# A change to a kernel

A Trainium2 kernel in Tile. Each change is traced through the code before it is run; then its result is given, and at the end why.

## The inputs

From the reference program:

~~~python
D_MODEL = 1024
BATCH = 1
SEQ = 256
DEPTH = 2
GRID_W = 64
CTX_LEN = 256
N_MIXERS = 2
N_RET_LAYERS = (DEPTH + 1) // 2
N_DIFF_LAYERS = DEPTH // 2
RET_HEADS = 4
RET_DK = D_MODEL // RET_HEADS
RET_DV = 2 * RET_DK
RET_CHUNK = 128
RET_IN = 2 * RET_HEADS * RET_DK + 3 * RET_HEADS * RET_DV
DIFF_HEADS = 8
DIFF_D = D_MODEL // (2 * DIFF_HEADS)
DIFF_Q_BLOCK = 128
FFN_HIDDEN = ((8 * D_MODEL // 3 + 127) // 128) * 128
CONV_W = 3
ROPE_BASE = 10000.0
EPS = 1e-6
DEPTH_2 = 1
HEAD_DIM = 64
N_HEADS_A = 8
N_HEADS_B = 8
D_A = N_HEADS_A * HEAD_DIM
D_B = N_HEADS_B * HEAD_DIM
N_IDX_HEADS = 8
IDX_DIM = 64
D_RNN = 512
N_RNN_BLOCKS = 8
RNN_BLOCK = D_RNN // N_RNN_BLOCKS
CONV_WIDTH = 4
LRU_C = 8.0
D_FF = 4 * D_MODEL
MOBA_BLOCK = 256
MOBA_TOPK = 3
DSA_MAX_TOPK = 256
Q_BLOCK = 128
N_BUCKETS = 32
MAX_DISTANCE = 128
N_BRANCHES = 3
N_ATTN_HEADS = N_HEADS_A + N_HEADS_B
NEG = -1e30
D_IN = sum(IN_SPLITS)
IN_OFFSETS = tuple(int(o) for o in np.cumsum(IN_SPLITS)[:-1])
def setup_inputs(seed=0):
    out = dict(first_inputs(seed))
    for name, value in second_inputs(seed + 1).items():
        if name != "x":
            out[name + "_2"] = value
    return out
def setup_inputs(seed=0):
    import zlib
    import numpy as np
    out = dict(_drawn_inputs(seed))
    spreads = {}
    factors = {'diff_lq1': 2.963,
     'diff_lk1': 4.29,
     'diff_lq2': 2.922,
     'diff_lk2': 3.953,
     'ffn_conv_b': 5.168,
     'b_r_2': 8.0,
     'b_i_2': 4.522}
    for name, (base, spread) in spreads.items():
        noise = np.random.default_rng([zlib.crc32(name.encode()), seed]).standard_normal(out[name].shape)
        drawn = base * np.exp(spread * noise) if base else spread * noise
        out[name] = __import__('jax').numpy.asarray(drawn.astype(out[name].dtype))
    for name, factor in factors.items():
        out[name] = (out[name] * factor).astype(out[name].dtype)
    return out
~~~

## The kernel

This version passes the check below. Parts that the changes do not touch are left out, as marked.

~~~python
# ... lines 1 to 5 stand in the diff
from concourse import mybir
from concourse._compat import with_exitstack
F32 = mybir.dt.float32
F32R = mybir.dt.float32r
F16 = mybir.dt.float16
AF = mybir.ActivationFunctionType
ALU = mybir.AluOpType
AX = mybir.AxisListType
P = 128
D = 1024
KC = 8
# ... lines 17 to 19 left out
LAM_INIT = 0.8 - 0.6 * math.exp(-0.3)
NEG = -1e30
CTX, X = 0, 1
DEBUG = {}
@with_exitstack
def block_kernel(ctx: ExitStack, tc: tile.TileContext, A, out):
    nc = tc.nc
    V, S, G, T = nc.vector, nc.scalar, nc.gpsimd, nc.tensor
    cst = ctx.enter_context(tc.tile_pool(name="cst", bufs=1))
    sp = ctx.enter_context(tc.tile_pool(name="sp", bufs=2))
    psp = ctx.enter_context(tc.tile_pool(name="psp", bufs=2, space=bass.MemoryType.PSUM))
    dp = ctx.enter_context(tc.tile_pool(name="dp", bufs=1, space=bass.MemoryType.DRAM))
# ... lines 32 to 35 left out
    def big(shape, dt=F32):
        return sp.tile(shape, dt, tag="big", bufs=14, name=nm("big"))
    def mid(shape, dt=F32):
        return sp.tile(shape, dt, tag="mid", bufs=4, name=nm("mid"))
    def sml(shape, dt=F32):
        n = 1
        for d in shape[1:]:
            n *= d
        if n <= 256:
            return sp.tile(shape, dt, tag="s1", bufs=5, name=nm("s1"))
        return sp.tile(shape, dt, tag="sml", bufs=4, name=nm("sml"))
    def tiny(shape, dt=F32):
        return sp.tile(shape, dt, tag="tiny", bufs=6, name=nm("tiny"))
    def junk():
        return sp.tile([P, 512], F32, tag="junk", bufs=1, name=nm("junk"))
    def bank():
        return psp.tile([P, 512], F32, tag="ps", bufs=2, name=nm("ps"))
    def nbank():
        return psp.tile([P, 512], F32, tag="nr", bufs=2, name=nm("nr"))
    def abank():
        return psp.tile([P, 512], F32, tag="at", bufs=4, name=nm("at"))
    def const(name, shape, dt=F32, make=None):
        t = cst.tile(shape, dt, name=name) if make is None else make(shape, dt)
        nc.sync.dma_start(t, A[name])
        return t
    def ph_a(shape, dt=F32):
        return sp.tile(shape, dt, tag="ph_a", bufs=1, name=nm("ph_a"))
    def ph_b(shape, dt=F32):
        return sp.tile(shape, dt, tag="ph_b", bufs=1, name=nm("ph_b"))
    def dump(key, ap):
        if key in DEBUG:
# ... lines 67 to 72 stand in the diff
        return st
    def split_w(st, half):
        hl = sp.tile([P, 2, 1024], F32R, tag="hl", bufs=5, name=nm("hl"))
        src = st[:, 1024 * half:1024 * half + 1024]
        S.activation(hl[:, 0, :], src, AF.Copy)
        V.tensor_tensor(hl[:, 1, :], src, f32(hl[:, 0, :]), op=ALU.subtract)
        return hl
    def wchunks(src):
        st = load_w(src)
        return [split_w(st, 0), split_w(st, 1)]
    def mm3(o, lh, ll, rh, rl, start, stop):
# ... lines 84 to 91 stand in the diff
        r = tiny([P, width])
        G.tensor_tensor(r, v, nhalf[:, 0:width], op=ALU.pow)
        return r
    def rms2(halves, n):
        ss = tiny([P, 2])
        for i in range(2):
            S.activation(junk()[:, 0:halves[i].shape[-1]], halves[i], AF.Square, scale=n ** -0.5,
                         accum_out=ss[:, i:i + 1])
# ... lines 100 to 126 stand in the diff
        gb = bg[:, 0, :]
        V.scalar_tensor_tensor(gb, pa, a_ind[:, g:g + 1], gb, op0=ALU.add, op1=ALU.add)
        V.tensor_tensor(gb, gb, bg[:, 1, :], op=ALU.mult)
        pt = nbank()
        for q in range(4):
            T.transpose(pt[:, 128 * q:128 * q + 128], gb[:, 128 * q:128 * q + 128], ident)
        vt = cst.tile([P, 2, 4, 4], F32, name=f"vec{l}{g}")
        V.tensor_copy(vt, pt.rearrange("p (q j r) -> p r j q", q=4, j=4, r=32)[:, 0:2])
        vec[l, g] = vt.rearrange("p s j q -> p s (j q)")
        if g > 0:
            j0 = 0 if g == 1 else 2
            for s in range(2):
                for j in range(2):
                    r = 32 * (j0 + j) + s
                    nc.sync.dma_start(grow[l, g - 1, s:s + 1, 512 * j:512 * j + 512], gb[r:r + 1, :])
    def ada_v(l, g):
        streams = (CTX, X) if l == 0 or g == 0 else (X,)
        pa = nbank()
        for half in range(2):
            acc = big([P, 2, 1024])
            for k in range(KC):
                t = mid([P, 1024])
                nc.sync.dma_start(t, A["ada_w"][(l * 3 + g) * 8 + k][:, 1024 * half:1024 * half + 1024])
                for s in streams:
                    if k == 0:
                        V.tensor_scalar(acc[:, s, :], t, cs[:, k, s:s + 1], None, op0=ALU.mult)
# ... lines 153 to 160 stand in the diff
                    T.matmul(pa[r:r + 32, :], sel[:, s, :], acc[:, s, 512 * j:512 * j + 512],
                             start=(i == 0), stop=(i == len(streams) - 1))
            if half == 0:
                yield
        ada_finish(l, g, pa)
        yield
    def gate_row(l, g, s):
        t = mid([P, D])
# ... lines 169 to 183 stand in the diff
            xn = sml([P, 4, 128])
            xf = xn.rearrange("p q t -> p (q t)")
            src = hs[:, tb, 512 * half:512 * half + 512]
            if half == 0:
                V.tensor_scalar(xf, src, r, None, op0=ALU.mult)
            else:
                S.activation(xf, src, AF.Copy, scale=r)
            pt = bank_of()
# ... lines 192 to 194 left out
    def scale_shift(o, i, k, scale_of, shift_of, on_act):
        if shift_of is None:
            if on_act:
                S.activation(o, i, AF.Copy, scale=scale_of(k))
            else:
                V.tensor_scalar(o, i, scale_of(k), None, op0=ALU.mult)
        elif on_act:
            S.activation(o, i, AF.Identity, bias=shift_of(k), scale=scale_of(k))
        else:
            V.tensor_scalar(o, i, scale_of(k), shift_of(k), op0=ALU.mult, op1=ALU.add)
    def norm_to_T(hs, scale_of, shift_of):
        uh = big([P, KC, 256], F32R)
        ul = big([P, KC, 256], F32R)
        def emit(tb, half, pt, u):
            for q in range(4):
                scale_shift(u[:, q, :], pt[:, 128 * q:128 * q + 128], 4 * half + q, scale_of, shift_of, q % 2 == 1)
            oh = uh[:, 4 * half:4 * half + 4, 128 * tb:128 * tb + 128]
            ol = ul[:, 4 * half:4 * half + 4, 128 * tb:128 * tb + 128]
            S.activation(oh, u, AF.Copy)
            V.tensor_tensor(ol, u, f32(oh), op=ALU.subtract)
        return lambda tb: norm_tb(hs, tb, emit), (uh, ul)
    def mod_T(l, which, s):
        if which == 0:
            v = vec[l, 0]
            return norm_to_T(h[s], lambda k: v[:, s, 8 + k:9 + k], lambda k: v[:, s, k:k + 1])
        v1, v2 = vec[l, 1], vec[l, 2]
        return norm_to_T(h[s], lambda k: v2[:, s, k:k + 1], lambda k: v1[:, s, 8 + k:9 + k])
# ... lines 222 to 229 left out
    SKEW = 4
    def rows_out(*args):
        for _ in rows_gen(*args):
            pass
    def rows_gen(srcs, nk, lhs, done, skew=0):
# ... lines 235 to 241 left out
        for src in srcs:
# ... lines 243 to 251 left out
        done(0, acc[0])
        for k, hl in late:
            step(k, 1, hl)
            yield
        done(1, acc[1])
    def rows_mm3(o, xh, xl, wh, wl, start, stop):
# ... lines 258 to 263 stand in the diff
        for j in range(NPAIR):
            if j % 4 == 0:
                hid.append(big([P, min(4, NPAIR - j), 2, 256], F32R))
# ... lines 267 to 272 stand in the diff
                    cch = (c0, c1)[k // 4]
                    o = 256 * (k % 4) + 128 * part
                    mm3(pv[:, 256 * part:256 * part + 256], cch[:, 0, o:o + 128], cch[:, 1, o:o + 128],
                        uh[:, k, :], ul[:, k, :], k == 0, k == KC - 1)
            t = sml([P, 256])
            V.tensor_scalar(t, pv[:, 256:512], cw[:, 1:2], cw[:, 3:4], op0=ALU.mult, op1=ALU.add)
# ... lines 279 to 282 left out
            S.activation(hd[:, 0, :], t, AF.Copy)
            V.tensor_tensor(hd[:, 1, :], t, f32(hd[:, 0, :]), op=ALU.subtract)
        g_t = gate_row(l, 2, s)
        def done(tb, banks):
            residual(h[s], tb, banks, g_t)
            nxt(tb)
# ... lines 289 to 341 stand in the diff
        S.dma_start(fcw[l], A["ffn_conv"][l])
    e_tab = const("e_tab", [P, 2, 512], F16, ph_b)
# ... lines 344 to 357 stand in the diff
        for _ in range(n):
            while more_ada:
                try:
                    next(more_ada[0])
                    break
                except StopIteration:
                    more_ada.pop(0)
    PSEG = {0: {0: [(0, 0, 0, 512)], 1: [(512, 128, 0, 384)], 2: [(896, 256, 0, 256)], 3: [(1152, 384, 0, 128)]},
            1: {0: [(0, 0, 384, 128), (128, 256, 128, 256)], 1: [(384, 0, 256, 256), (640, 256, 0, 256)],
                2: [(896, 256, 384, 128)], 3: [(1024, 256, 256, 256)]}}
    def pcol(d, jb, qb):
        for (c, p0, m0, w) in PSEG[d][jb]:
# ... lines 370 to 397 stand in the diff
            dump("q0", qk[:, 0])
        gtab = mid([P, 2, 512])
        for d in range(2):
            S.activation(gtab[:, d, :], e_tab[:, d, :], AF.Exp, scale=lg[:, 4 * d + hd:4 * d + hd + 1])
            o = 384 * d
            V.tensor_tensor(gtab[:, d, o:o + 128], gtab[:, d, o:o + 128], tri[:, d, :], op=ALU.mult)
# ... lines 404 to 411 stand in the diff
                pb = bank()
                for k in range(KC):
                    o = 512 * (k % 2)
# ... lines 415 to 426 stand in the diff
                return pp[d][:, part, c:c + w]
            o = 384 * d + c - 896
            return pp[2][:, part, o:o + w]
        for jb in range(4):
            pb = abank()
# ... lines 432 to 435 left out
            for d in range(2):
                for (c, p0, m0, w) in PSEG[d][jb]:
                    t = sml([P, 512])
                    V.scalar_tensor_tensor(t[:, 0:w], pb[:, p0:p0 + w], 1.0 / 16.0,
                                           gtab[:, d, m0:m0 + w], op0=ALU.mult, op1=ALU.mult)
# ... lines 441 to 451 stand in the diff
            for d in range(2):
                js = [(jb, pcol(d, jb, qb)) for jb in range(4) if pcol(d, jb, qb) is not None]
                for i, (jb, c) in enumerate(js):
                    rows_mm3(ob[d], pslice(d, c, 128, 0), pslice(d, c, 128, 1), vh[:, jb, :], vl[:, jb, :],
                             i == 0, i == len(js) - 1)
                S.activation(junk(), ob[d], AF.Square, scale=512 ** -0.5, accum_out=ss[:, d:d + 1])
            v = tiny([P, 2])
            V.tensor_scalar(v, ss, EPS, None, op0=ALU.add)
            r = power(v, 2)
            for d in range(2):
                V.scalar_tensor_tensor(sg[d][:, qb, :], ob[d], r[:, d:d + 1], sg[d][:, qb, :],
                                       op0=ALU.mult, op1=ALU.mult)
            G.tensor_tensor(sg[0][:, qb, :], sg[0][:, qb, :], sg[1][:, qb, :], op=ALU.add)
# ... lines 465 to 471 stand in the diff
        pt = nbank()
        for q in range(4):
            T.transpose(pt[:, 128 * q:128 * q + 128], src[:, 128 * q:128 * q + 128], ident)
        ptv = pt.rearrange("p (q t) -> p q t", q=4)
        k0 = 4 * (hd % 2)
# ... lines 477 to 479 left out
        V.tensor_tensor(ol, ptv, f32(oh), op=ALU.subtract)
    for s in (CTX, X):
        yT_r[s] = ([big([P, 8, 256], F32R) for _ in range(2)], [big([P, 8, 256], F32R) for _ in range(2)])
        for tb in range(2):
            yt = big([P, NH - 1, 512])
            nc.sync.dma_start(yt, yscr[2 * s + tb].rearrange("h p f -> p h f"))
            for hd in range(NH - 1):
                y_feat(s, tb, hd, yt[:, hd, :])
# ... lines 488 to 494 stand in the diff
        h[s] = big([P, 2, D])
        nc.sync.dma_start(h[s], A["ctx" if s == CTX else "x"])
        def done(tb, banks):
            residual(h[s], tb, banks, g_t)
# ... lines 499 to 527 stand in the diff
        uh, ul = u
        for tb in range(2):
            cs_ = slice(128 * tb, 128 * tb + 128)
            pb = bank()
            for k in range(KC):
# ... lines 533 to 538 stand in the diff
        pt = nbank()
        for q in range(4):
            T.transpose(pt[:, 128 * q:128 * q + 128], t[:, 128 * q:128 * q + 128], ident)
        S.activation(dst[:, :, pos:pos + 128], pt.rearrange("p (q t) -> p q t", q=4), AF.Copy)
    def evac_k_ctx(g):
# ... lines 544 to 550 stand in the diff
            t = sml([P, 8, 64])
            V.tensor_tensor(t, pb.rearrange("p (s e) -> p s e", s=8),
                            dcos[:, tb:tb + 1, :].to_broadcast([P, 8, 64]), op=ALU.mult)
            t2 = sml([P, 8, 2, 2, 16])
            pv = pb.rearrange("p (s a b e) -> p s a b e", s=8, a=2, b=2)
            sn = dsin[:, tb, :].rearrange("p (a b e) -> p a b e", a=2, b=2)
            for a in range(2):
                for b in range(2):
                    V.tensor_tensor(t2[:, :, a, b, :], pv[:, :, a, 1 - b, :],
                                    sn[:, a:a + 1, b, :].to_broadcast([P, 8, 16]), op=ALU.mult)
# ... lines 561 to 589 stand in the diff
        e, pT = [un[:, 0, :], un[:, 1, :]], un[:, 2, :]
        y, y2 = un[:, 3, 0:128], un[:, 3, 128:256]
# ... lines 592 to 594 left out
        for sb in range(2):
# ... lines 596 to 604 left out
        V.tensor_scalar(e[1], e[1], r2, None, op0=ALU.mult)
        V.scalar_tensor_tensor(e[0], e[0], rz[:, 0:1], e[1], op0=ALU.mult, op1=ALU.add)
        yield
        pt = nbank()
# ... lines 609 to 617 left out
        V.tensor_scalar(v, ss, EPS, None, op0=ALU.add)
# ... lines 619 to 627 left out
    def pipeline(units):
        live = []
        units = list(units)
        while units or live:
            if units:
                live.append(units.pop(0))
            for u in list(live):
                try:
                    next(u)
                except StopIteration:
                    live.remove(u)
            yield
    def weave(*gens):
        gens = [list(g) for g in gens]
        while gens:
            for g in list(gens):
                for _ in range(g[1]):
                    try:
                        next(g[0])
                    except StopIteration:
                        gens.remove(g)
                        break
    def run(gen):
        for _ in gen:
            pass
# ... lines 653 to 675 stand in the diff
    a = bscr[:, :, :]
    for i in range(2):
        nc.sync.dma_start(bias[i], bass.AP(tensor=a.tensor, offset=a.offset + 127 + i * 8 * P * 383,
                                           ap=[[382, P], [P * 383, 8], [1, 256]]))
    def projT(i, evac):
        c0, c1 = wchunks(A["mix_in"][i])
        pb = bank()
        for m in range(2):
            for k in range(KC):
                cch = (c0, c1)[k // 4]
# ... lines 686 to 693 left out
    def projR512(i, dst):
        ch = wchunks(A["mix_in"][i]) + wchunks(A["mix_in"][i + 1])
        for tb in range(2):
# ... lines 697 to 709 left out
    pb = bank()
    for k in range(KC):
        cch, o = kw[k // 4], 256 * (k % 4)
        mm3(pb[:, 0:256], cch[:, 0, o:o + 128], cch[:, 1, o:o + 128], uh[:, k, :], ul[:, k, :], k == 0, k == KC - 1)
    S.activation(kiT, pb[:, 0:256], AF.Copy)
    pb = bank()
    for k in range(KC):
        cch, o = kw[k // 4], 256 * (k % 4) + 128
        mm3(pb[:, 0:256], cch[:, 0, o:o + 128], cch[:, 1, o:o + 128], uh[:, k, :], ul[:, k, :], k == 0, k == KC - 1)
    wiT = sml([P, 256])
    V.tensor_copy(wiT, pb[:, 0:256])
    for tb in range(2):
        pt = bank()
        T.transpose(pt[:, 0:128], wiT[:, 128 * tb:128 * tb + 128], ident)
# ... lines 724 to 730 stand in the diff
    scores = [sml([P, 128 * (qb + 1)]) for qb in range(2)]
    def index_scores():
        for qb in range(2):
            nk = 128 * (qb + 1)
            sc = scores[qb]
            for h2 in range(2):
                for e in range(2):
# ... lines 738 to 744 left out
                    for i in range(2):
                        hd = 4 * h2 + 2 * i + e
# ... lines 747 to 760 left out
        for qb in range(2):
# ... lines 762 to 770 left out
    def attn_unit(br, h2, e, qb):
# ... lines 772 to 779 left out
        pb = abank()
# ... lines 781 to 790 left out
        V.tensor_reduce(mx, lt, axis=AX.X, op=ALU.max)
# ... lines 792 to 798 left out
        pt = nbank()
# ... lines 800 to 809 left out
        for i in range(2):
            c0 = 64 * (4 * h2 + 2 * i + e)
# ... lines 812 to 815 left out
        if e == 1 and qb == 1:
            pov = po.rearrange("p (i t) -> p i t", i=2)
            yh_ = yT[br][:, 0, 2 * h2:2 * h2 + 2, :]
            S.activation(yh_, pov, AF.Copy)
            V.tensor_tensor(yT[br][:, 1, 2 * h2:2 * h2 + 2, :], pov, f32(yh_), op=ALU.subtract)
        yield
    def attention(br):
        yT[br] = big([P, 2, 4, 256], F32R)
# ... lines 824 to 835 stand in the diff
        at, ygl = pr[2][:, 0], pr[2][:, 1]
        yield from projT512(15, xp)
        for b in range(4):
            V.tensor_scalar(xcv[:, b, :], xp[:, b, :], lruc[:, b, 3:4], lruc[:, b, 4:5], op0=ALU.mult, op1=ALU.add)
# ... lines 840 to 844 left out
        for w, dst in ((0, rt), (1, it_)):
# ... lines 846 to 854 left out
        S.activation(flat(rt), flat(rt), AF.Tanh, scale=0.5)
        S.activation(flat(rt), flat(rt), AF.Sqrt, scale=-1.0)
        S.activation(flat(ygl), flat(ygl), AF.Gelu_apprx_tanh)
        yield
        V.scalar_tensor_tensor(flat(rt), flat(at), 1.0, flat(rt), op0=ALU.add, op1=ALU.mult)
        V.scalar_tensor_tensor(flat(it_), flat(it_), 1.0, flat(xcv), op0=ALU.add, op1=ALU.mult)
        V.scalar_tensor_tensor(flat(rt), flat(rt), 0.5, flat(it_), op0=ALU.mult, op1=ALU.mult)
        for b in range(4):
            V.tensor_tensor_scan(xcv[:, b, :], at[:, b, :], rt[:, b, :], 0.0, op0=ALU.mult, op1=ALU.add)
        G.tensor_tensor(flat(xcv), flat(xcv), flat(ygl), op=ALU.mult)
# ... lines 865 to 907 left out
    nf, (uh, ul) = norm_to_T(h[X], lambda k: g2[:, 1, k:k + 1], None)
# ... lines 909 to 929 left out
        c0, c1 = wchunks(A["mlp_up"][i])
        pb = bank()
# ... lines 932 to 955 left out
    res = []
# ... lines 957 to 963 left out
def _pvec(v):
    return v.reshape(-1, P).T
def layout(inp):
    I = {k: np.asarray(v) for k, v in inp.items()}
    f = np.float32
    L = {}
# ... lines 970 to 979 left out
    for l in range(2):
        plan = [[(None, 0), (ng[l, 0], 1)], [(ng[l, 1], 0), (None, 0)], [(ng[l, 2], 1), (ng[l, 3], 0)]]
        for g in range(3):
            for v in range(2):
                gv, one = plan[g][v]
                for j in range(2):
                    for s in range(2):
                        row = 32 * (2 * v + j) + s
                        o = 2048 * g + 1024 * v + 512 * j
                        bg[l * 3 + g, row, 0] = I["ada_b"][l][o:o + 512]
# ... lines 990 to 996 stand in the diff
    perm = np.concatenate([dA, dA + 64])
    for hd in range(NH):
        tiles += _tiles(w, [hd * 256 + perm, 1024 + hd * 256 + perm], 8)
        for o in (2048, 4096, 6144):
            tiles += _tiles(w, [np.arange(o + hd * 512, o + hd * 512 + 512)], 4)
    L["ret_in"] = np.stack(tiles)
    L["ret_out"] = np.stack(_tiles(I["ret_w_out"][0], [np.arange(1024)], 2))
# ... lines 1004 to 1010 left out
    L["e_tab"] = np.stack([np.maximum(m - j, 0), np.maximum(j + 384 - m, 0)], 1).astype(np.float16)
    i = np.arange(P)[None]
    L["tri"] = np.stack([(i >= j), (i <= j)], 1).astype(np.float16)
    sp = np.zeros((P, 12), f)
# ... lines 1015 to 1021 stand in the diff
        up += _tiles(wu, [np.concatenate([np.arange(128 * q, 128 * q + 128), 2816 + np.arange(128 * q, 128 * q + 128)])
                          for q in range(NPAIR)], 8)
        dn += _tiles(I["ffn_w_down"][l], [np.arange(1024)], 2)
        cv.append(np.stack([_pvec(I["ffn_conv_w"][l][t]) for t in range(3)] + [_pvec(I["ffn_conv_b"][l])], 2))
    L["ffn_up"], L["ffn_down"], L["ffn_conv"] = np.stack(up), np.stack(dn), np.stack(cv)
    L["diff_in"] = np.stack(_tiles(I["diff_w_in"][0], _cols(0, 512, 6), 4))
    L["diff_out"] = np.stack(_tiles(I["diff_w_out"][0], [np.arange(1024)], 2))
# ... lines 1029 to 1043 left out
    nf = np.maximum(n, 1).astype(f)
# ... lines 1045 to 1065 left out
    ch = [[_tiles(I[q][0], [c], 4)[0] for q in ("w_pa_2", "w_pb_2", "w_pc_2")] for c in _cols(0, 256, 4)]
    ch = sum(ch, [])
# ... lines 1068 to 1083 left out
    gw = np.zeros((P, 2, 4, P), f)
# ... lines 1085 to 1103 left out
~~~

## The check

Each version is built for the chip and then run in the instruction-level simulator with its race detector on. The run must end, and the outputs must be finite and agree with the reference within bounds. A version can fail by a data race, a semaphore race, a deadlock, NaN or inf, wrong values, a read of memory that it has not written, or a refusal by the build. The simulator fills memory that was never written with NaN and refuses most reads of bytes that still belong to an earlier tile. Tile gives a tile its slot at its first write; tiles of one tag take their slots in the order in which the code first writes them, while other ready work may be reordered; a deadlock over slots is found when the kernel is built.

## Change 1, to the kernel above

~~~diff
--- before.py
+++ after.py
@@ -1,5 +1,5 @@
 import math
-from contextlib import ExitStack
+from contextlib import ExitStack, contextmanager
 import numpy as np
 import concourse.bass as bass
 import concourse.tile as tile
@@ -67,6 +67,18 @@
             nc.sync.dma_start(DEBUG[key], ap)
     def f32(ap):
         return ap.bitcast(F32)
+    @contextmanager
+    def in_order():
+        traced = nc.cur_bb.bb.instructions
+        last = traced[-1] if len(traced) else None
+        yield
+        start = 0 if last is None else next(k for k in reversed(range(len(traced))) if traced[k] is last) + 1
+        prev = {i.engine: i.name for i in traced[:start]}
+        for i in traced[start:]:
+            if i.engine in prev:
+                tc.add_manual_dep(i, prev[i.engine], mybir.DependencyInfo(
+                    mybir.DependencyClass.NoSync, mybir.DependencyReason.DATA), reason="in_order")
+            prev[i.engine] = i.name
     def load_w(src):
         st = sp.tile([P, 2048], F32, tag="st", bufs=2, name=nm("st"))
         nc.sync.dma_start(st, src)
@@ -84,8 +96,8 @@
         T.matmul(o, lh, rh, start=start, stop=False)
         T.matmul(o, lh, rl, start=False, stop=False)
         T.matmul(o, ll, rh, start=False, stop=stop)
+    cc = const("cc", [P, 54])
     ident = const("ident", [P, P])
-    cc = const("cc", [P, 16])
     nhalf = cst.tile([P, 16], F32, name="nhalf")
     V.memset(nhalf, -0.5)
     def power(v, width=1):
@@ -100,27 +112,17 @@
         v = tiny([P, 1])
         V.tensor_scalar(v, ss[:, 0:1], ss[:, 1:2], EPS, op0=ALU.add, op1=ALU.add)
         return power(v)
-    cs = cst.tile([P, 8, 32], F32, name="cs")
-    V.memset(cs, 0.0)
-    S.activation(cs[:, :, 0], cc[:, 0:8], AF.Silu)
-    S.activation(cs[:, :, 1], cc[:, 8:16], AF.Silu)
+    cs = cst.tile([P, 8, 2], F32, name="cs")
+    S.activation(cs.rearrange("p k s -> p s k"), cc[:, 0:16].rearrange("p (s k) -> p s k", s=2), AF.Silu)
+    cs32 = sml([P, 8, 32])
+    V.memset(cs32, 0.0)
+    V.tensor_copy(cs32[:, :, 0:2], cs)
     sel = cst.tile([P, 2, 32], F32, name="sel")
     V.memset(sel, 0.0)
     for i in range(2):
         V.memset(sel[:, i, i:i + 1], 1.0)
     vec = {}
     grow = dp.tile([2, 2, 2, D], F32, name="grow")
-    def ada_steps(l, g, load=load_w):
-        pa = nbank()
-        for k in range(KC):
-            st = load(A["ada_w"][(l * 3 + g) * 8 + k])
-            for j in range(4):
-                T.matmul(pa[32 * j:32 * j + 32, :], cs[:, k, :], st[:, 512 * j:512 * j + 512],
-                         start=(k == 0), stop=(k == KC - 1))
-            if k < KC - 1:
-                yield
-        ada_finish(l, g, pa)
-        yield
     def ada_finish(l, g, pa):
         bg = mid([P, 2, 512])
         nc.sync.dma_start(bg, A["ada_bg"][l * 3 + g])
@@ -153,8 +155,7 @@
                     else:
                         V.scalar_tensor_tensor(acc[:, s, :], t, cs[:, k, s:s + 1], acc[:, s, :],
                                                op0=ALU.mult, op1=ALU.add)
-                if k < KC - 1:
-                    yield
+                yield
             for i, s in enumerate(streams):
                 for j in range(2):
                     r = 32 * (2 * half + j)
@@ -169,15 +170,59 @@
         a = grow[l, g - 1, s, :]
         nc.sync.dma_start(t, bass.AP(tensor=a.tensor, offset=a.offset, ap=[[0, P], [1, D]]))
         return t
-    h = [big([P, 2, D]), big([P, 2, D])]
-    S.dma_start(h[CTX], A["ctx"])
-    S.dma_start(h[X], A["x"])
-    def load_big(src):
-        st = big([P, 2048])
-        nc.sync.dma_start(st, src)
-        return st
-    a_ind = const("ada_ind", [P, 3])
-    first_ada = [load_big(A["ada_w"][k]) for k in range(KC)]
+    lgt = cc[:, 42:54]
+    def softplus_neg(n_cols):
+        z = cst.tile([P, n_cols], F32, name="sp_z")
+        e = cst.tile([P, n_cols], F32, name="sp_e")
+        d = cst.tile([P, n_cols], F32, name="sp_d")
+        q = cst.tile([P, n_cols], F32, name="sp_q")
+        V.tensor_scalar(z, lgt, -1.0, None, op0=ALU.mult)
+        V.tensor_tensor(d, lgt, z, op=ALU.max)
+        S.activation(e, d, AF.Exp, scale=-1.0)
+        V.tensor_scalar(d, e, 2.0, None, op0=ALU.add)
+        V.reciprocal(d, d)
+        V.tensor_tensor(e, e, d, op=ALU.mult)
+        V.tensor_tensor(d, e, e, op=ALU.mult)
+        V.tensor_scalar(q, d, 1.0 / 17.0, 1.0 / 15.0, op0=ALU.mult, op1=ALU.add)
+        for c in (13.0, 11.0, 9.0, 7.0, 5.0, 3.0, 1.0):
+            V.tensor_tensor(q, q, d, op=ALU.mult)
+            V.tensor_scalar(q, q, 1.0 / c, None, op0=ALU.add)
+        V.tensor_tensor(q, q, e, op=ALU.mult)
+        V.tensor_scalar(z, z, 0.0, None, op0=ALU.max)
+        V.scalar_tensor_tensor(q, q, 2.0, z, op0=ALU.mult, op1=ALU.add)
+        return q
+    spl = softplus_neg(12)
+    lg = cst.tile([P, 8], F32, name="lg")
+    V.tensor_scalar(lg, spl[:, 0:8], -1.0, None, op0=ALU.mult)
+    def load_first(half):
+        res = []
+        for i in range(4):
+            st = big([P, 2, 1024])
+            nc.sync.dma_start(st, A["ada_w"][2 * i:2 * i + 2][:, :, 1024 * half:1024 * half + 1024]
+                              .rearrange("k p f -> p k f"))
+            res.append(st)
+        return res
+    def ada_first_mm(pa, ws, i0, i1):
+        for k in range(2 * i0, 2 * i1):
+            for j in range(4):
+                T.matmul(pa[32 * j:32 * j + 32, 0:256], cs32[:, k, :], ws[k // 2][:, k % 2, 256 * j:256 * j + 256],
+                         start=(k == 0), stop=(k == KC - 1))
+    def ada_first(half, pa):
+        sb = sml([P, 256])
+        V.tensor_copy(sb, pa[:, 0:256])
+        pt = nbank()
+        for q in range(2):
+            T.transpose(pt[:, 128 * q:128 * q + 128], sb[:, 128 * q:128 * q + 128], ident)
+        vt = cst.tile([P, 2, 8], F32, name=f"first{half}")
+        b = cc[:, 16 + 8 * half:24 + 8 * half]
+        V.tensor_tensor(vt.rearrange("p s (j q) -> p s j q", j=4),
+                        pt[:, 0:256].rearrange("p (q j r) -> p r j q", q=2, j=4)[:, 0:2],
+                        b.rearrange("p (j q) -> p j q", j=4).unsqueeze(1).to_broadcast([P, 2, 4, 2]), op=ALU.add)
+        if half == 1:
+            V.scalar_tensor_tensor(vt, vt, 1.0, cc[:, 32:40].unsqueeze(1).to_broadcast([P, 2, 8]),
+                                   op0=ALU.add, op1=ALU.mult)
+        return vt
+    h = [None, None]
     def norm_tb(hs, tb, emit, bank_of=nbank):
         r = rms2([hs[:, tb, 0:512], hs[:, tb, 512:1024]], D)
         for half in range(2):
@@ -258,6 +303,13 @@
         T.matmul(o, xh, wh, start=start, stop=False)
         T.matmul(o, xh, wl, start=False, stop=False)
         T.matmul(o, xl, wh, start=False, stop=stop)
+    pending = []
+    def flush(n=100):
+        while pending and n:
+            pending.pop(0)()
+            n -= 1
+    def later(f):
+        return lambda tb: pending.append(lambda: f(tb))
     def ffn(l, s, uT, nxt, skew):
         uh, ul = uT
         hid = []
@@ -267,6 +319,8 @@
             hd = hid[-1][:, j % 4]
             cw = fcw[l][:, j, :]
             c0, c1 = wchunks(A["ffn_up"][l * NPAIR + j])
+            if j in (3, 5):
+                flush(1)
             pv = nbank() if j % 3 == 2 and j > 4 else bank()
             for part in (1, 0):
                 for k in range(KC):
@@ -289,53 +343,117 @@
         rows_out([A["ffn_down"][l * 11 + i] for i in range(11)], NPAIR,
                  lambda k, tb: (hid[k // 4][:, k % 4, 0, 128 * tb:128 * tb + 128],
                                 hid[k // 4][:, k % 4, 1, 128 * tb:128 * tb + 128]), done, skew)
-    raw = [None, None]
-    for s in (CTX, X):
-        raw[s] = big([P, KC, 256])
-        def emit(tb, half, pt, u, s=s):
+    raw = [big([P, KC, 256]), big([P, KC, 256])]
+    def raw_norm(s, tbs=(0, 1)):
+        def emit(tb, half, pt, u):
             o = raw[s][:, 4 * half:4 * half + 4, 128 * tb:128 * tb + 128]
             V.tensor_copy(o, pt.rearrange("p (q t) -> p q t", q=4))
-        for tb in range(2):
+        for tb in tbs:
             norm_tb(h[s], tb, emit, abank)
-    for _ in ada_steps(0, 0, lambda src: first_ada.pop(0)):
-        pass
-    lgt = cst.tile([P, 12], F32, name="lgt")
-    S.dma_start(lgt, A["softplus_in"])
-    def softplus_neg(n_cols):
-        z = cst.tile([P, n_cols], F32, name="sp_z")
-        e = cst.tile([P, n_cols], F32, name="sp_e")
-        d = cst.tile([P, n_cols], F32, name="sp_d")
-        q = cst.tile([P, n_cols], F32, name="sp_q")
-        V.tensor_scalar(z, lgt, -1.0, None, op0=ALU.mult)
-        V.tensor_tensor(d, lgt, z, op=ALU.max)
-        S.activation(e, d, AF.Exp, scale=-1.0)
-        V.tensor_scalar(d, e, 2.0, None, op0=ALU.add)
-        V.reciprocal(d, d)
-        V.tensor_tensor(e, e, d, op=ALU.mult)
-        V.tensor_tensor(d, e, e, op=ALU.mult)
-        V.tensor_scalar(q, d, 1.0 / 17.0, 1.0 / 15.0, op0=ALU.mult, op1=ALU.add)
-        for c in (13.0, 11.0, 9.0, 7.0, 5.0, 3.0, 1.0):
-            V.tensor_tensor(q, q, d, op=ALU.mult)
-            V.tensor_scalar(q, q, 1.0 / c, None, op0=ALU.add)
-        V.tensor_tensor(q, q, e, op=ALU.mult)
-        V.tensor_scalar(z, z, 0.0, None, op0=ALU.max)
-        V.scalar_tensor_tensor(q, q, 2.0, z, op0=ALU.mult, op1=ALU.add)
-        return q
-    spl = softplus_neg(12)
-    lg = cst.tile([P, 8], F32, name="lg")
-    V.tensor_scalar(lg, spl[:, 0:8], -1.0, None, op0=ALU.mult)
-    U = [None, None]
-    for s in (CTX, X):
-        uh, ul = big([P, KC, 256], F32R), big([P, KC, 256], F32R)
-        v = vec[0, 0]
+    def mod_first(s, shift, u):
+        uh, ul = u
+        def split(k, t):
+            S.activation(uh[:, k:k + 2], t, AF.Copy)
+            V.tensor_tensor(ul[:, k:k + 2], t, f32(uh[:, k:k + 2]), op=ALU.subtract)
+        last = None
+        for k in range(0, KC, 2):
+            t = sml([P, 2, 256])
+            for i in range(2):
+                scale_shift(t[:, i, :], raw[s][:, k + i, :], k + i, lambda k: v_scale[:, s, k:k + 1],
+                            (lambda k: v_shift[:, s, k:k + 1]) if shift else None, i == 1)
+            if last:
+                split(*last)
+                yield
+            last = (k, t)
+        split(*last)
+        yield
+    def pair():
+        return big([P, KC, 256], F32R), big([P, KC, 256], F32R)
+    def qk_mm(pb, ch, s, u):
+        uh, ul = u
+        for m in range(2):
+            for k in range(KC):
+                cch = ch[k // 4]
+                o = 256 * (k % 4) + 128 * m
+                mm3(pb[m][:, 256 * s:256 * s + 256], cch[:, 0, o:o + 128], cch[:, 1, o:o + 128],
+                    uh[:, k, :], ul[:, k, :], k == 0, k == KC - 1)
+    def shift_bias(ch):
+        pa = nbank()
         for k in range(KC):
-            scale_shift(raw[s][:, k, :], raw[s][:, k, :], k, lambda k: v[:, s, 8 + k:9 + k],
-                        lambda k: v[:, s, k:k + 1], k % 2 == 1)
-            if k % 2 == 1:
-                ks = slice(k - 1, k + 1)
-                S.activation(uh[:, ks], raw[s][:, ks], AF.Copy)
-                V.tensor_tensor(ul[:, ks], raw[s][:, ks], f32(uh[:, ks]), op=ALU.subtract)
-        U[s] = (uh, ul)
+            j, o = k % 4, 256 * (k % 4)
+            for part in range(2):
+                T.matmul(pa[32 * j:32 * j + 32, 0:256], sh32[:, k, :], f32(ch[k // 4][:, part, o:o + 256]),
+                         start=(k < 4 and part == 0), stop=(k >= 4 and part == 1))
+        sb = sml([P, 256])
+        S.activation(sb, pa[:, 0:256], AF.Copy)
+        pt = nbank()
+        for m in range(2):
+            T.matmul(pt[:, 2 * m:2 * m + 2], sb[:, 128 * m:128 * m + 128], cc[:, 40:42], start=True, stop=True)
+        b = tiny([P, 4])
+        V.tensor_copy(b, pt[:, 0:4])
+        return b
+    def qk_k(pb, ch, s, u, ks):
+        uh, ul = u
+        for k in ks:
+            for m in range(2):
+                cch = ch[k // 4]
+                o = 256 * (k % 4) + 128 * m
+                mm3(pb[m][:, 256 * s:256 * s + 256], cch[:, 0, o:o + 128], cch[:, 1, o:o + 128],
+                    uh[:, k, :], ul[:, k, :], k == 0, k == KC - 1)
+    UA, U = [None, None], [None, None]
+    opening = in_order()
+    opening.__enter__()
+    h = [big([P, 2, D]), big([P, 2, D])]
+    nc.sync.dma_start(h[CTX], A["ctx"])
+    w_scale = load_first(1)
+    st_qk = [load_w(A["ret_in"][0])]
+    nc.sync.dma_start(h[X], A["x"])
+    st_qk.append(load_w(A["ret_in"][1]))
+    w_shift = load_first(0)
+    pa = nbank()
+    ada_first_mm(pa, w_scale, 0, 2)
+    raw_norm(CTX, (0,))
+    ada_first_mm(pa, w_scale, 2, 3)
+    raw_norm(CTX, (1,))
+    ada_first_mm(pa, w_scale, 3, 4)
+    v_scale = ada_first(1, pa)
+    pb_q, pb_k = [abank(), abank()], [abank(), abank()]
+    UA[CTX] = pair()
+    ch_q = []
+    for i, _ in enumerate(mod_first(CTX, False, UA[CTX])):
+        if i % 2 == 0:
+            ch_q.append(split_w(st_qk[0], i // 2))
+        qk_k(pb_q, ch_q, CTX, UA[CTX], (2 * i, 2 * i + 1))
+    ch_k = [split_w(st_qk[1], 0)]
+    raw_norm(X, (0,))
+    ch_k.append(split_w(st_qk[1], 1))
+    raw_norm(X, (1,))
+    qk_k(pb_k, ch_k, CTX, UA[CTX], range(KC))
+    pa = nbank()
+    ada_first_mm(pa, w_shift, 0, 4)
+    UA[X] = pair()
+    for i, _ in enumerate(mod_first(X, False, UA[X])):
+        qk_k(pb_q, ch_q, X, UA[X], (2 * i, 2 * i + 1))
+    v_shift = ada_first(0, pa)
+    sh32 = sml([P, 8, 32])
+    G.memset(sh32, 0.0)
+    V.tensor_copy(sh32[:, :, 0:2], v_shift.rearrange("p s k -> p k s"))
+    qk_k(pb_k, ch_k, X, UA[X], range(KC))
+    st_v = [load_w(A["ret_in"][2 + i]) for i in range(2)]
+    ch_v = []
+    U[CTX] = pair()
+    for i, _ in enumerate(mod_first(CTX, True, U[CTX])):
+        if i == 1:
+            ch_v.append(split_w(st_v[0], 0))
+    first_qk = [(pb_q, shift_bias(ch_q))]
+    ch_v.append(split_w(st_v[0], 1))
+    ch_v.append(split_w(st_v[1], 0))
+    first_qk.append((pb_k, shift_bias(ch_k)))
+    U[X] = pair()
+    for i, _ in enumerate(mod_first(X, True, U[X])):
+        if i == 0:
+            ch_v.append(split_w(st_v[1], 1))
+    a_ind = const("ada_ind", [P, 3])
     dump("u_ctx", f32(U[CTX][0]))
     fcw = [cst.tile([P, NPAIR, 4], F32, name=f"fcw{l}") for l in range(2)]
     for l in range(2):
@@ -344,14 +462,6 @@
     tri = const("tri", [P, 2, 128], F16)
     rtab = const("rtab", [P, 2, 256], F32, ph_a)
     rcos, rsin = rtab[:, 0, :], rtab[:, 1, :]
-    relb = const("relb", [33, 16])
-    onehot = const("onehot", [33, 384], F32, sml)
-    pb = nbank()
-    T.matmul(pb[0:16, 0:384], relb, onehot, start=True, stop=True)
-    btab = sml([16, 384])
-    V.tensor_copy(btab, pb[0:16, 0:384])
-    bscr = dp.tile([16, P, 383], F32, name="bscr")
-    nc.sync.dma_start(bscr, btab[:, 0:383].unsqueeze(1).to_broadcast([16, P, 383]))
     yscr = dp.tile([4, NH - 1, P, 512], F32, name="yscr")
     more_ada = [ada_v(l, g) for (l, g) in ((0, 1), (0, 2), (1, 0), (1, 1), (1, 2))]
     def ada_some(n):
@@ -370,28 +480,32 @@
             if p0 <= 128 * qb < p0 + w:
                 return c + 128 * qb - p0
         return None
+    ada_late = 1
+    ada_rate = (1, 1, 2, 2)
     for hd in range(NH):
         base = hd * 8
         qk = big([P, 2, 2, 512])
         for which in range(2):
-            c0, c1 = wchunks(A["ret_in"][base + which])
-            pb = [bank(), bank()]
-            for m in range(2):
+            if hd == 0:
+                pb, b = first_qk[which]
+            else:
+                ch, b = wchunks(A["ret_in"][base + which]), None
+                pb = [bank(), bank()]
                 for s in range(2):
-                    uh, ul = U[s]
-                    for k in range(KC):
-                        cch = (c0, c1)[k // 4]
-                        o = 256 * (k % 4) + 128 * m
-                        mm3(pb[m][:, 256 * s:256 * s + 256], cch[:, 0, o:o + 128], cch[:, 1, o:o + 128],
-                            uh[:, k, :], ul[:, k, :], k == 0, k == KC - 1)
+                    qk_mm(pb, ch, s, U[s])
             dst = qk[:, which]
             for m in range(2):
-                S.activation(dst[:, m, 0:256], pb[m][:, 0:256], AF.Copy)
+                if b is None:
+                    S.activation(dst[:, m, 0:256], pb[m][:, 0:256], AF.Copy)
+                else:
+                    S.activation(dst[:, m, 0:256], pb[m][:, 0:256], AF.Identity, bias=b[:, 2 * m:2 * m + 1])
             t = [sml([P, 256]) for _ in range(4)]
-            V.tensor_tensor(t[0], pb[0][:, 256:512], rcos, op=ALU.mult)
-            V.tensor_tensor(t[1], pb[1][:, 256:512], rsin, op=ALU.mult)
-            V.tensor_tensor(t[2], pb[0][:, 256:512], rsin, op=ALU.mult)
-            V.tensor_tensor(t[3], pb[1][:, 256:512], rcos, op=ALU.mult)
+            for i, (m, tab) in enumerate(((0, rcos), (1, rsin), (0, rsin), (1, rcos))):
+                if b is None:
+                    V.tensor_tensor(t[i], pb[m][:, 256:512], tab, op=ALU.mult)
+                else:
+                    V.scalar_tensor_tensor(t[i], pb[m][:, 256:512], b[:, 2 * m + 1:2 * m + 2], tab,
+                                           op0=ALU.add, op1=ALU.mult)
             G.tensor_tensor(dst[:, 0, 256:512], t[0], t[1], op=ALU.subtract)
             G.tensor_tensor(dst[:, 1, 256:512], t[2], t[3], op=ALU.add)
         if hd == 0:
@@ -404,8 +518,8 @@
         vh = big([P, 4, 512], F32R)
         vl = big([P, 4, 512], F32R)
         sg = [big([P, 4, 512]), big([P, 4, 512])]
-        def rows512(i0, evac):
-            ch = wchunks(A["ret_in"][base + i0]) + wchunks(A["ret_in"][base + i0 + 1])
+        def rows512(i0, evac, ch=None):
+            ch = ch or wchunks(A["ret_in"][base + i0]) + wchunks(A["ret_in"][base + i0 + 1])
             for tb4 in range(4):
                 uh, ul = U[tb4 // 2]
                 cs_ = slice(128 * (tb4 % 2), 128 * (tb4 % 2) + 128)
@@ -415,12 +529,13 @@
                     rows_mm3(pb, uh[:, k, cs_], ul[:, k, cs_], ch[k // 2][:, 0, o:o + 512],
                              ch[k // 2][:, 1, o:o + 512], k == 0, k == KC - 1)
                 evac(tb4, pb)
+                ada_some(ada_rate[hd])
         def evac_v(tb4, pb):
             S.activation(vh[:, tb4, :], pb, AF.Copy)
             V.tensor_tensor(vl[:, tb4, :], pb, f32(vh[:, tb4, :]), op=ALU.subtract)
-        ada_some(4)
-        rows512(2, evac_v)
-        ada_some(4)
+        rows512(2, evac_v, ch_v if hd == 0 else None)
+        if hd == 0:
+            opening.__exit__(None, None, None)
         pp = [big([P, 2, 896], F32R), big([P, 2, 896], F32R), big([P, 2, 768], F32R)]
         def pslice(d, c, w, part):
             if c < 896:
@@ -441,11 +556,8 @@
                     hi, lo = pslice(d, c, w, 0), pslice(d, c, w, 1)
                     S.activation(hi, t[:, 0:w], AF.Copy)
                     G.tensor_tensor(lo, t[:, 0:w], f32(hi), op=ALU.subtract)
-        ada_some(4)
         rows512(4, lambda tb4, pb: S.activation(sg[0][:, tb4, :], pb, AF.Silu))
-        ada_some(4)
         rows512(6, lambda tb4, pb: S.activation(sg[1][:, tb4, :], pb, AF.Silu))
-        ada_some(4)
         def retain(qb):
             ss = tiny([P, 2])
             ob = [abank(), abank()]
@@ -465,7 +577,17 @@
         if hd < NH - 1:
             for qb in range(4):
                 retain(qb)
+                ada_some(ada_rate[hd])
                 nc.sync.dma_start(yscr[qb, hd], sg[0][:, qb, :])
+    with in_order():
+        relb = const("relb", [33, 16])
+        onehot = const("onehot", [33, 384], F32, sml)
+        pb = nbank()
+        T.matmul(pb[0:16, 0:384], relb, onehot, start=True, stop=True)
+        btab = sml([16, 384])
+        V.tensor_copy(btab, pb[0:16, 0:384])
+        bscr = dp.tile([16, P, 383], F32, name="bscr")
+        nc.sync.dma_start(bscr, btab[:, 0:383].unsqueeze(1).to_broadcast([16, P, 383]))
     yT_r = {}
     def y_feat(s, tb, hd, src):
         yh, yl = yT_r[s]
@@ -488,7 +610,8 @@
         for tb in range(2):
             retain(2 * s + tb)
             y_feat(s, tb, NH - 1, sg[0][:, 2 * s + tb, :])
-    ada_some(100)
+    while len(more_ada) > 3:
+        ada_some(1)
     def ret_out(s, nxt, skew):
         yh, yl = yT_r[s]
         g_t = gate_row(0, 1, s)
@@ -499,29 +622,33 @@
             nxt[0](tb)
         def mk():
             f, u = mod_T(0, 1, s)
-            nxt[0] = f
+            nxt[0] = f if s == CTX else later(f)
             nxt[1] = u
         mk()
-        rows_out([A["ret_out"][i] for i in range(8)], 16,
+        gen = rows_gen([A["ret_out"][i] for i in range(8)], 16,
                  lambda k, tb: (yh[k // 8][:, k % 8, 128 * tb:128 * tb + 128],
                                 yl[k // 8][:, k % 8, 128 * tb:128 * tb + 128]), done, skew)
+        for _ in gen:
+            ada_some(ada_late)
         return nxt[1]
     uc = ret_out(CTX, [None, None], 0)
     dump("h_ret_ctx", h[CTX])
     ux = ret_out(X, [None, None], 0)
+    ada_some(100)
     dump("h_ret_x", h[X])
     f, uc1 = mod_T(1, 0, CTX)
-    ffn(0, CTX, uc, f, 0)
+    ffn(0, CTX, uc, later(f), 0)
     dump("h_ffn_ctx", h[CTX])
     uc = uc1
     f, ux1 = mod_T(1, 0, X)
-    ffn(0, X, ux, f, SKEW)
+    ffn(0, X, ux, later(f), SKEW)
     ux = ux1
     dump("h_ffn_x", h[X])
     kT = [big([P, 4, 512]) for _ in range(2)]
     vv = [big([P, 4, 512]) for _ in range(2)]
     qT = big([P, 8, 256])
-    dtab = const("dtab", [P, 2, 2, 64], F32, ph_a)
+    with in_order():
+        dtab = const("dtab", [P, 2, 2, 64], F32, ph_a)
     dcos, dsin = dtab[:, 0], dtab[:, 1]
     def proj512(i0, u, evac):
         ch = wchunks(A["diff_in"][i0]) + wchunks(A["diff_in"][i0 + 1])
@@ -533,6 +660,7 @@
                 o = 512 * (k % 2)
                 rows_mm3(pb, uh[:, k, cs_], ul[:, k, cs_], ch[k // 2][:, 0, o:o + 512],
                          ch[k // 2][:, 1, o:o + 512], k == 0, k == KC - 1)
+            flush(1)
             evac(tb, pb)
             yield
     def heads_T(t, dst, pos):
@@ -544,7 +672,7 @@
         def f(tb, pb):
             t = sml([P, 512])
             S.activation(t, pb, AF.Copy)
-            heads_T(t, kT[g], 256 + 128 * tb)
+            pending.append(lambda: heads_T(t, kT[g], 256 + 128 * tb))
         return f
     def evac_rope(dst, heads):
         def f(tb, pb):
@@ -561,29 +689,33 @@
             t3 = sml([P, 512])
             G.tensor_tensor(t3, t.rearrange("p s e -> p (s e)"),
                             t2.rearrange("p s a b e -> p (s a b e)"), op=ALU.add)
-            heads_T(t3, dst[:, heads], 128 * tb)
+            pending.append(lambda: heads_T(t3, dst[:, heads], 128 * tb))
         return f
-    def ctx_kv(g):
-        yield from proj512(4 + 2 * g, uc, evac_k_ctx(g))
-        yield from proj512(8 + 2 * g, uc, lambda tb, pb: S.activation(vv[g][:, 2 + tb, :], pb, AF.Copy))
-    lq = const("lq", [P, 4, 64], F32, sml)
-    lpr = sml([P, 2, 64])
-    V.tensor_tensor(lpr[:, 0, :], lq[:, 0, :], lq[:, 1, :], op=ALU.mult)
-    V.tensor_tensor(lpr[:, 1, :], lq[:, 2, :], lq[:, 3, :], op=ALU.mult)
-    lsum = cst.tile([P, 2], F32, name="lsum")
-    V.tensor_reduce(lsum, lpr, axis=AX.X, op=ALU.add)
-    lexp = cst.tile([P, 2], F32, name="lexp")
-    S.activation(lexp, lsum, AF.Exp)
-    nlam = cst.tile([P, 1], F32, name="nlam")
-    V.tensor_tensor(nlam, lexp[:, 1:2], lexp[:, 0:1], op=ALU.subtract)
-    V.tensor_scalar(nlam, nlam, -LAM_INIT, None, op0=ALU.add)
-    subg = const("subg", [P, 128], F32, ph_b)
+    def ctx_k(g):
+        return proj512(4 + 2 * g, uc, evac_k_ctx(g))
+    def ctx_v(g):
+        return proj512(8 + 2 * g, uc, lambda tb, pb: S.activation(vv[g][:, 2 + tb, :], pb, AF.Copy))
+    with in_order():
+        lq = const("lq", [P, 4, 64], F32, sml)
+        lpr = sml([P, 2, 64])
+        V.tensor_tensor(lpr[:, 0, :], lq[:, 0, :], lq[:, 1, :], op=ALU.mult)
+        V.tensor_tensor(lpr[:, 1, :], lq[:, 2, :], lq[:, 3, :], op=ALU.mult)
+        lsum = cst.tile([P, 2], F32, name="lsum")
+        V.tensor_reduce(lsum, lpr, axis=AX.X, op=ALU.add)
+        lexp = cst.tile([P, 2], F32, name="lexp")
+        S.activation(lexp, lsum, AF.Exp)
+        nlam = cst.tile([P, 1], F32, name="nlam")
+        V.tensor_tensor(nlam, lexp[:, 1:2], lexp[:, 0:1], op=ALU.subtract)
+        V.tensor_scalar(nlam, nlam, -LAM_INIT, None, op0=ALU.add)
+        subg = const("subg", [P, 128], F32, ph_b)
     yTh = big([P, 8, 256], F32R)
     yTl = big([P, 8, 256], F32R)
-    def x_qkv(g):
-        yield from proj512(4 + 2 * g, ux, evac_rope(kT[g], slice(0, 4)))
-        yield from proj512(8 + 2 * g, ux, lambda tb, pb: S.activation(vv[g][:, tb, :], pb, AF.Copy))
-        yield from proj512(0 + 2 * g, ux, evac_rope(qT, slice(4 * g, 4 * g + 4)))
+    def x_k(g):
+        return proj512(4 + 2 * g, ux, evac_rope(kT[g], slice(0, 4)))
+    def x_v(g):
+        return proj512(8 + 2 * g, ux, lambda tb, pb: S.activation(vv[g][:, tb, :], pb, AF.Copy))
+    def x_q(g):
+        return proj512(0 + 2 * g, ux, evac_rope(qT, slice(4 * g, 4 * g + 4)))
     def diff_unit(g, hq, qb, s_bank, o_bank):
         hd = 4 * g + hq
         un = big([P, 4, 512])
@@ -653,23 +785,30 @@
     def chain(*gens):
         for g in gens:
             yield from g
-    run(ctx_kv(0))
-    run(x_qkv(0))
-    weave((pipeline(diff_unit(0, hq, qb, abank, abank) for qb in range(2) for hq in range(4)), 1),
-          (chain(ctx_kv(1), x_qkv(1)), 1))
+    run(ctx_k(0))
+    run(ctx_v(0))
+    flush()
+    run(chain(x_k(0), x_q(0), x_v(0)))
+    flush()
     g_t = gate_row(1, 1, X)
-    nf, ux = mod_T(1, 1, X)
+    nf, ux2 = mod_T(1, 1, X)
     def done(tb, banks):
         residual(h[X], tb, banks, g_t)
         nf(tb)
-    weave((pipeline(diff_unit(1, hq, qb, bank, nbank) for qb in range(2) for hq in range(4)), 1),
-          (rows_gen([A["diff_out"][i] for i in range(4)], 8,
-                    lambda k, tb: (yTh[:, k, 128 * tb:128 * tb + 128], yTl[:, k, 128 * tb:128 * tb + 128]),
-                    done, SKEW), 1))
+    units = pipeline(diff_unit(g, hq, qb, *((bank, nbank) if g else (abank, abank)))
+                     for g in range(2) for qb in range(2) for hq in range(4))
+    fill = chain(ctx_k(1), x_k(1), x_q(1), ctx_v(1), x_v(1),
+                 rows_gen([A["diff_out"][i] for i in range(4)], 8,
+                          lambda k, tb: (yTh[:, k, 128 * tb:128 * tb + 128], yTl[:, k, 128 * tb:128 * tb + 128]),
+                          done, SKEW))
+    for _ in units:
+        next(fill)
+    run(fill)
     dump("h_diff", h[X])
-    g2 = const("g2", [P, 2, 8])
+    with in_order():
+        g2 = const("g2", [P, 2, 8])
     nf2, uT = norm_to_T(h[X], lambda k: g2[:, 0, k:k + 1], None)
-    ffn(1, X, ux, nf2, SKEW)
+    ffn(1, X, ux2, nf2, SKEW)
     dump("h_fb", h[X])
     uh, ul = uT
     bias = [big([P, 8, 256]) for _ in range(2)]
@@ -724,7 +863,8 @@
         V.tensor_copy(wi[:, tb, :], pt[:, 0:8])
     qiT = mid([P, 4, 256])
     run(projT512(1, qiT))
-    cmask = const("cmask", [P, 256], F32, ph_a)
+    with in_order():
+        cmask = const("cmask", [P, 256], F32, ph_a)
     idx_scale = (8 ** -0.5) * (64 ** -0.5)
     pen_t = ph_b([P, 384])
     pen = [pen_t[:, 0:128], pen_t[:, 128:384]]
@@ -824,12 +964,13 @@
         yield from pipeline(attn_unit(br, h2, e, qb) for h2 in range(2) for e in range(2) for qb in range(2))
     flat = lambda t: t.rearrange("p a t -> p (a t)")
     def recurrence():
-        lruc = const("lruc", [P, 4, 8])
-        gw = const("gw", [P, 2, 4, 128], F32, mid)
-        hb = cst.tile([P, 2, 4], F32, name="hb")
-        V.tensor_scalar(hb, lruc[:, :, 5:7].rearrange("p b c -> p c b"), 0.5, None, op0=ALU.mult)
-        nsp = cst.tile([P, 4], F32, name="nsp")
-        V.tensor_scalar(nsp, spl[:, 8:12], -4.0, None, op0=ALU.mult)
+        with in_order():
+            lruc = const("lruc", [P, 4, 8])
+            gw = const("gw", [P, 2, 4, 128], F32, mid)
+            hb = cst.tile([P, 2, 4], F32, name="hb")
+            V.tensor_scalar(hb, lruc[:, :, 5:7].rearrange("p b c -> p c b"), 0.5, None, op0=ALU.mult)
+            nsp = cst.tile([P, 4], F32, name="nsp")
+            V.tensor_scalar(nsp, spl[:, 8:12], -4.0, None, op0=ALU.mult)
         pr = [big([P, 2, 4, 256]) for _ in range(3)]
         xp, xcv = pr[0][:, 0], pr[0][:, 1]
         rt, it_ = pr[1][:, 0], pr[1][:, 1]
@@ -990,7 +1131,12 @@
                         ind[row, g] = one
                         bg[l * 3 + g, row, 1] = 1.0 if gv is None else gv[512 * j:512 * j + 512]
     L["ada_bg"], L["ada_ind"] = bg, ind
-    L["cc"] = np.concatenate([L["cc"][:, 8:16], L["cc"][:, 0:8]], 1)
+    pick = np.zeros((P, 2), f)
+    for r in range(P):
+        if r % 32 < 2:
+            pick[r, r % 32] = 1.0
+    L["cc"] = np.concatenate([L["cc"][:, 8:16], L["cc"][:, 0:8], _pvec(I["ada_b"][0][0:1024]),
+                              _pvec(I["ada_b"][0][1024:2048]), _pvec(I["norm_g"][0, 0]), pick], 1)
     w = I["ret_w_in"][0]
     tiles = []
     dA = np.concatenate([np.arange(0, 64), np.arange(128, 192)])
@@ -1015,7 +1161,7 @@
     sp[:, 0:4] = I["ret_decay_f"][0][None]
     sp[:, 4:8] = I["ret_decay_b"][0][None]
     sp[:, 8:12] = _pvec(I["lru_lambda_2"][0])
-    L["softplus_in"] = sp
+    L["cc"] = np.concatenate([L["cc"], sp], 1)
     up, cv, dn = [], [], []
     for l in range(2):
         wu = I["ffn_w_up"][l]
~~~

### Trace

1. Hunks in order.
- `in_order` adds a NoSync edge per engine between consecutive traced instructions.
- `cc` grows from 16 to 54 columns; `cs` shrinks to [P,8,2]; `cs32` (tag s1) is new; `ada_steps` goes; `ada_v` yields at every k.
- softplus reads `cc[:, 42:54]`; `load_first`, `ada_first_mm` and `ada_first` replace group (0,0).
- `pending`, `flush` and `later` defer norms, flushed in `ffn` at j = 3, 5.
- A new opening uses tags big, st, hl, nr, at, s1, sml; head 0's q and k come from unshifted `UA` plus a bias.
- `relb`/`bscr` moves behind the heads; ada steps are spread through them and through `ret_out`.
- diff attention becomes one pipeline of 16 units beside one `fill` chain.
- `layout` packs `cc` and drops `softplus_in`.

2. `cc` columns: 16 (c), 8 shift bias, 8 scale bias, 8 norm gain, 2 pick, 12 softplus, in total 54. The reads are `cc[:, 0:16]`, `cc[:, 16 + 8 * half:24 + 8 * half]` (16:24 and 24:32), `32:40`, `40:42`, `42:54`. All match, and half 1 is the scale, `ada_b[0][1024:2048]`.

3. `ada_first`: quadrant j of `pa` holds weight columns 256j..256j+255, all 32 rows written because `cs32` has 32 columns. After the transpose, `pt[p, 128q+32j+r]` is column 256j+128q+p, chunk 2j+q, and `vt` is viewed as (j q) with q=2. For chunk 5, j=2 and q=1: right. Then (v+1)·gain, as `ada_finish` gave through `a_ind` and `bg`.

4. Is `shift_bias` sound? Quadrant j takes k=j (`start` on part 0), then k=j+4, `stop` on part 1. Each quadrant starts once, and the Trainium skill's PSUM page says a starting matmul clears bits in its bank over the quadrants written, so the four groups are independent. Rows with r%32 ≥ 2 are zero by the memset of `sh32`; `pick` sums rows 32j+s. `b[:, 2m+s]` is read as `2 * m` for CTX and `2 * m + 1` for X. The product of (raw·scale + shift) with W is thus rebuilt, and `(pb + b) * tab` adds before the rotation.

5. `pb_q` holds CTX in columns 0:256 and X in 256:512. X's start clears bits only, not data, and all eight CTX k are issued before X's k=0; PE keeps matmul order. `mod_first` yields four times, after chunks (0,1), (2,3), (4,5), (6,7); `qk_k` at i uses 2i, 2i+1, and `ch_q` has its second entry at i=2, just when k=4 needs it. Closed.

6. Tag at (4): CTX's norm tiles go first and leave; `pb_q` takes 2; X's norm tiles use the other 2 twice; `pb_k`, although created earlier, is first written after them and takes those 2. All four leave at head 0's evacuation, before `pb = abank()` in the jb loop.

7. Tag hl (5): `ch_q` 2, `ch_k` 2, first `ch_v` 1 fill it. The second and third `ch_v` follow `shift_bias(ch_q)`, the last reader of both `ch_q`; the fourth follows `shift_bias(ch_k)`. Tag st: both halves of both `st_qk` are split before `st_v` loads. Tag s1 (5): `cs32`, one `sb`, `sh32` overlap at most briefly.

8. Tag big (14): h[CTX], 4 scale, h[X], 4 shift = 10, raw CTX 11, `UA[CTX]` 13, raw X 14. `UA[X]` follows the last `w_scale` matmul, which freed four. Later U 4, qk 1, vh/vl 2, sg 2, pp 3, ada accumulator 1 = 13. Fits.

9. Ada steps: 8+1+8+1 = 18 per group, 90 in all; heads issue 16+16+32+24 = 88. So the fifth group's second accumulator is still live in the `y_feat` phase. Does this deadlock? For X, the naive count is 7 + 8 + yt + 1 = 17. Yet `retain(2)` and `retain(3)` first-write no big tile and are ready work; run early they free vh, vl, pp and `sg[1]`. The last ada step needs no big slot either. `vec[0,1]` and `vec[0,2]` were finished before `ret_out`; `ada_some(100)` stands before `mod_T(1, 0, CTX)`.

10. Is a deferred norm read too early? `ret_out(X)` queues two, flushed at j=3 and 5 of `ffn(0, CTX)`, before `ffn(0, X)` reads `ux`. That ffn likewise flushes `uc1`. `ux1` is flushed in `ctx_k(0)`'s two blocks, and `x_k(0)` comes later. `heads_T` entries leave by the two `flush()` calls.

11. Pipeline against fill: unit 8 (g=1) starts on tick 9. `kT[1]` is complete after fill 5 and `qT` after fill 7. `x_v(1)` writes its last `vv[1]` block in fill 10, after the tick-10 unit steps. If a unit used `vv` on its second step, it would be traced before that write. The `yield` before `pt = nbank()` is visible; whether another stands in the score part is in left-out lines, so this stays open and the printed lines show no failure.

12. Output rows: the fill reaches `rows_gen` on tick 11. With one step per k, as the earlier weave needed, k=4 falls on tick 15, and its unit ends on tick 9+Y, Y being the yields of a unit. The old weave needed 1+Y ≤ 5, so Y ≤ 4; the new bound is Y ≤ 6, looser. Ticks are 16+Y ≤ 20; the fill gives 10 + 12 = 22, so `next(fill)` does not run out under that count.

13. `in_order` edges run from later to earlier instructions of one engine, always in program order, so they make no cycle by themselves where live counts fit. `traced[k] is last` depends on object identity in the builder, which the printed lines do not settle. ScalarE's Identity with a [P,1] bias is legal by the skill's ScalarE page, and VectorE with one PSUM input by its PSUM page.

14. Forecast: no certain fault appears. The riskiest new access is unit 8's read of `vv[1]` beside `x_v(1)`; a third-step use, after fill 10, closes it. `chain(ctx_k(1), x_k(1), x_q(1), ctx_v(1), x_v(1), ...)` puts every other operand early enough. A pass is the likelier result.

Verdict before the run: it passes the check (chance of passing: 75 in 100).

### Result

The version passed the check.

## Why change 1 passed

A near version read memory that it had not written, or went out of bounds:

~~~text
RuntimeError: Attempt to read data for sbuf tensor big_1199_9107 (id: 982) accessed memory that's potentially conflicting with
  - big_922_6707 (line 37, id: 752)
~~~

From that version to this one:

~~~diff
--- before.py
+++ after.py
@@ -792,5 +792,5 @@
     flush()
     g_t = gate_row(1, 1, X)
-    nf, ux = mod_T(1, 1, X)
+    nf, ux2 = mod_T(1, 1, X)
     def done(tb, banks):
         residual(h[X], tb, banks, g_t)
@@ -809,5 +809,5 @@
         g2 = const("g2", [P, 2, 8])
     nf2, uT = norm_to_T(h[X], lambda k: g2[:, 0, k:k + 1], None)
-    ffn(1, X, ux, nf2, SKEW)
+    ffn(1, X, ux2, nf2, SKEW)
     dump("h_fb", h[X])
     uh, ul = uT
~~~

The weakest place is the name `ux`. `x_k`, `x_q` and `x_v` look it up when called, and `fill = chain(ctx_k(1), x_k(1), x_q(1), ctx_v(1), x_v(1), ...)` calls them after the mod_T(1, 1, X) line. The norm tiles made there are written only when `done` calls `nf(tb)`, inside the `rows_gen` that ends the same `fill`.

`nf, ux2 = mod_T(1, 1, X)` keeps `ux` on the layer-1 input, whose writes `flush(1)` issues during `ctx_k(0)`; `ffn(1, X, ux2, nf2, SKEW)` takes the new pair.

The near version bound the new pair to `ux`, so group 1's X projections (`x_k`, `x_q`, `x_v`) were handed tiles nobody had yet written. Its message is a read of `big_1199_9107` over memory of `big_922_6707`: likely such a projection reading its `uh` or `ul`, since the reading instruction is not named. Only these two renamed lines separate the runs.

The rule is Python name binding in the code, plus the check's stated refusal to read bytes of an earlier tile. Before the change, `weave(... chain(ctx_kv(1), x_qkv(1)) ...)` ran out before `nf, ux = mod_T(1, 1, X)`, so reusing the name was harmless there.

On a chip. No chip run of this version is shown, and a pass in the simulator leaves that open.

The trace in hindsight. The pass was forecast, but no step looked at `ux` against `ux2`; step 1 does not list the rename, and step 14 calls the `vv[1]` read the riskiest. Step 10 came nearest, placing the old `ux` norms in `ctx_k(0)`.

One sentence is false, the last of step 10: the `heads_T` entries do not leave by the two `flush()` calls. Each is popped by a `flush(1)` in a later block of `proj512`, so both `flush()` calls find `pending` empty, and group 1's entries are queued only after them, in `fill`. The outcome is unaffected, and step 11's counts already rest on `flush(1)`. Recounted: 18 yields for each ada group and 88 of 90 issued in the heads; 17 as the naive big count; `kT[1]` after fill 5, `qT` after fill 7, `vv[1]` after fill 10.

The pass settles, at the build, step 9's question of a slot deadlock and step 13's object identity, and, in the simulator, step 11's `vv[1]` timing. Steps 11 and 12 rested on left-out lines of `diff_unit` and `rows_gen`.

To carry over. When projections move past a call that rebinds their input's name, check for each generator when that name is looked up and whether the tile it then denotes is written before the first read.
